# A change to a kernel

A Trainium2 kernel in raw Bass. Each change is traced through the code before it is run; then its result is given, and at the end why.

## The inputs

From the reference program:

~~~python
D_MODEL = 1024
BATCH = 1
SEQ = 256
DEPTH = 2
ATTN_WIDTH = D_MODEL // 2
HEAD_DIM = 64
N_ATTN_HEADS = ATTN_WIDTH // HEAD_DIM
DILATED_PATTERNS = ((128, 1), (512, 4), (2048, 16))
REL_BUCKETS = 32
REL_MAX_DISTANCE = 1024
SSM_WIDTH = D_MODEL - ATTN_WIDTH
SSM_GROUP = 16
SSM_GROUPS = SSM_WIDTH // SSM_GROUP
SSM_STATE = 64
STEP_MIN = 1e-3
STEP_MAX = 1e-1
PEER_HEADS = 8
PEER_KEYS = 128
PEER_EXPERTS = PEER_KEYS * PEER_KEYS
PEER_QUERY_DIM = 128
PEER_TOPK = 16
PEER_CHUNK = 128
EPS = 1e-6
NEG_INF = -1e30
kernel_name = "hybrid_dilated_attn_s5_peer_encoder"
_drawn_inputs = setup_inputs
def setup_inputs(seed: int = 0) -> dict:
    key = jax.random.key(seed)
    ks = jax.random.split(key, 24)
    f32 = jnp.float32
    def nrm(k, shape, scale):
        return jax.random.normal(k, shape, f32) * scale
    mix_in = 3 * ATTN_WIDTH + SSM_WIDTH
    ssm_shape = (DEPTH, 2, SSM_GROUPS, SSM_STATE)
    return {
        "x": nrm(ks[0], (BATCH, SEQ, D_MODEL), 1.0),
        "w_in": nrm(ks[1], (DEPTH, D_MODEL, mix_in), D_MODEL ** -0.5),
        "w_out": nrm(ks[2], (DEPTH, D_MODEL, D_MODEL), D_MODEL ** -0.5),
        "rel_bias": nrm(ks[3], (REL_BUCKETS, N_ATTN_HEADS), 0.5),
        "g_attn": 1.0 + nrm(ks[4], (DEPTH, ATTN_WIDTH), 0.05),
        "g_ssm": 1.0 + nrm(ks[5], (DEPTH, SSM_WIDTH), 0.05),
        "norm_mix": 1.0 + nrm(ks[6], (DEPTH, D_MODEL), 0.05),
        "norm_ffn": 1.0 + nrm(ks[7], (DEPTH, D_MODEL), 0.05),
        "lam_re": -0.5 + nrm(ks[8], ssm_shape, 0.01),
        "lam_im": math.pi * jnp.arange(SSM_STATE, dtype=f32) + nrm(ks[9], ssm_shape, 0.01),
        "log_step": jax.random.uniform(ks[10], (DEPTH, 2, SSM_GROUPS), f32,
                                       minval=math.log(STEP_MIN), maxval=math.log(STEP_MAX)),
        "b_re": nrm(ks[11], (DEPTH, 2, SSM_GROUPS, SSM_STATE, SSM_GROUP), (2 * SSM_GROUP) ** -0.5),
        "b_im": nrm(ks[12], (DEPTH, 2, SSM_GROUPS, SSM_STATE, SSM_GROUP), (2 * SSM_GROUP) ** -0.5),
        "c_re": nrm(ks[13], (DEPTH, 2, SSM_GROUPS, SSM_GROUP, SSM_STATE), (2 * SSM_STATE) ** -0.5),
        "c_im": nrm(ks[14], (DEPTH, 2, SSM_GROUPS, SSM_GROUP, SSM_STATE), (2 * SSM_STATE) ** -0.5),
        "d_skip": nrm(ks[15], (DEPTH, SSM_WIDTH), 1.0),
        "w_glu": nrm(ks[16], (DEPTH, SSM_WIDTH, 2 * SSM_WIDTH), SSM_WIDTH ** -0.5),
        "w_query": nrm(ks[17], (DEPTH, D_MODEL, PEER_HEADS * PEER_QUERY_DIM), D_MODEL ** -0.5),
        "sub_keys": nrm(ks[18], (DEPTH, 2, PEER_HEADS, PEER_KEYS, PEER_QUERY_DIM // 2),
                         (PEER_QUERY_DIM // 2) ** -0.5),
        "expert_u": nrm(ks[19], (DEPTH, PEER_EXPERTS, D_MODEL), D_MODEL ** -0.5),
        "expert_v": nrm(ks[20], (DEPTH, PEER_EXPERTS, D_MODEL), PEER_HEADS ** -0.5),
        "norm_final": 1.0 + nrm(ks[21], (D_MODEL,), 0.05),
    }
def setup_inputs(seed=0):
    import zlib
    import numpy as np
    out = dict(_drawn_inputs(seed))
    spreads = {}
    factors = {}
    for name, (base, spread) in spreads.items():
        noise = np.random.default_rng([zlib.crc32(name.encode()), seed]).standard_normal(out[name].shape)
        drawn = base * np.exp(spread * noise) if base else spread * noise
        out[name] = __import__('jax').numpy.asarray(drawn.astype(out[name].dtype))
    for name, factor in factors.items():
        out[name] = (out[name] * factor).astype(out[name].dtype)
    return out
~~~

## The kernel

This version passes the check below. Parts that the changes do not touch are left out, as marked.

~~~python
import concourse.bass as bass
from concourse import mybir
from contextlib import ExitStack
F32 = mybir.dt.float32
F32R = mybir.dt.float32r
U32 = mybir.dt.uint32
ALU = mybir.AluOpType
ACT = mybir.ActivationFunctionType
AX = mybir.AxisListType
P = 128
D = 1024
S = 256
DEPTH = 2
AW = 512
HD = 64
NH = 8
NQ = 4
DC = D // P
TT = S // P
NT = 8
PH = 8
PK = 128
TOPK = 16
EPS = 1e-6
ROUND = 12582912.0
GRID14 = 768.0
TWO_PI_A = 6.28125
TWO_PI_B = 0.0019353071795864769
INV_TWO_PI = 0.15915494309189535
TWO_PI_BELOW = 6.28318501
HALF_PI = 1.5707963267948966
LOWEST = -3.0e38
NCONST = 3 * P + 32
TOEP = 2 * S
EARLY = 32
HOT = 8
assert HOT * PK == D
def encoder(nc, x, w_in, w_out, w_glu, w_query, keys, expert_u, expert_v, rel_bias, gains,
            norm_final, ssm_par, ssm_b, ssm_c, consts, bucket_rows, out):
    ctx = ExitStack()
    with ctx:
        def sb(name, shape, dt=F32):
            return ctx.enter_context(nc.sbuf_tensor(name, shape, dt))
        def sem(name):
            return ctx.enter_context(nc.semaphore(name))
# ... lines 46 to 54 left out
        sel_T = sb("sel_T", [P, 3, S])
# ... lines 56 to 58 left out
        w_hl = [sb(f"w_hl{i}", [P, 2, S], F32R) for i in range(2)]
        u_raw = [sb(f"u_raw{i}", [P, DC, P]) for i in range(2)]
        v_raw_all = sb("v_raw", [P, 2 * D])
        v_raw = [v_raw_all[:, i * D:(i + 1) * D] for i in range(2)]
        u_all = v_raw_all[:, :].rearrange("p (q r t) -> p q r t", q=NQ, r=2)
        act_w = sb("act_w", [P, 2, S])
        hot1 = [v_raw[b][:, :].rearrange("p (j n) -> p j n", j=HOT) for b in range(2)]
        hot2 = [u_raw[b][:, :, :] for b in range(2)]
        arena = sb("arena", [P, PK * S])
        gates = arena[:, :].rearrange("p (c t) -> p c t", t=S)
        at = [0]
        def take(words):
            at[0] += words
            assert at[0] <= PK * S
            return arena[:, at[0] - words:at[0]]
        xs_f = take(TT * D)
        xs = xs_f.rearrange("p (a n) -> p a n", a=TT)
# ... lines 76 to 78 left out
        slots = take(4 * S)
        c_raw = slots[:, 0:NT * 2 * 32].rearrange("p (n r m) -> p n r m", n=NT, r=2)
        qT, kT = (slots[:, i * S:(i + 1) * S] for i in (2, 3))
        ssm = slots.rearrange("p (a n) -> p a n", a=TT)
        v_sb = take(TT * P).rearrange("p (a n) -> p a n", a=TT)
        attn = take(TT * AW).rearrange("p (a n) -> p a n", a=TT)
        assert at[0] >= EARLY * S
        hT_f = take(DC * S)
        hT = hT_f.rearrange("p (k t) -> p k t", k=DC)
        mixn = hT_f.rearrange("p (a n) -> p a n", a=TT)
        bias_f = take(NH * 3 * P)
        bias = bias_f.rearrange("p (h n) -> p h n", h=NH)
        big = at[0]
        tab = take(2 * NT * S).rearrange("p (s n t) -> p s n t", s=2, n=NT)
        turn_f = take(2 * 2 * S)
        turn = turn_f.rearrange("p (s r t) -> p s r t", s=2, r=2)
        turn2 = take(2 * 2 * S).rearrange("p (s r t) -> p s r t", s=2, r=2)
# ... lines 96 to 119 left out
        at[0] = big
        def again(words):
            return take(words)
# ... lines 123 to 134 left out
        pick = again(2 * TT * S).rearrange("p (b a i j) -> p b a i j", b=2, a=TT, i=TOPK)
        sel = again(3 * TT * PH * TOPK).rearrange("p (k a h j) -> p k a h j", k=3, a=TT, h=PH)
        gsum = again(TT * PH).rearrange("p (a h) -> p a h", a=TT)
        assert at[0] <= big + DC * D
        xb = xs
        gfin = arena[:, TT * D:TT * D + D]
        rel_sb = arena[0:33, 8192:8192 + NH]
        rows_sb = arena[0:33, 8704:8704 + TOEP]
        toep_sb = arena[0:NH, 9216:9216 + TOEP]
        ps = ctx.enter_context(nc.psum_tensor("ps", [P, 8, 512], F32))
        toep_d = nc.dram_tensor("toep_scratch", [NH, TOEP], F32, kind="Internal")
        x_d = nc.dram_tensor("x_scratch", [P, TT * D], F32, kind="Internal")
        s_const = sem("s_const")
        s_memset = sem("s_memset")
        s_xin = sem("s_xin")
# ... lines 150 to 152 left out
        s_toep_sb = sem("s_toep_sb")
        s_toep_d = sem("s_toep_d")
        s_gain = sem("s_gain")
        s_par = sem("s_par")
        s_bias = sem("s_bias")
# ... lines 158 to 161 left out
        s_tr = sem("s_tr")
        s_hT = sem("s_hT")
# ... lines 164 to 221 left out
        s_hot1 = sem("s_hot1")
        s_hot2 = sem("s_hot2")
        s_gated = sem("s_gated")
        s_hot_free = sem("s_hot_free")
        s_gmul = sem("s_gmul")
        s_gates = sem("s_gates")
# ... lines 228 to 241 left out
        block = ctx.enter_context(nc.Block())
        def col(ap, i, n=1):
            return ap[:, bass.ds(i, n)]
        def over(ap, n):
            return ap.unsqueeze(1).broadcast_to([ap.shape[0], n, ap.shape[1]])
        @block.sync
        def _(sp):
            sp.dma_start(cst[:, :], consts).then_inc(s_const, 16)
            sp.dma_start(xs, x.rearrange("(a p) n -> p a n", p=P)).then_inc(s_xin, 16)
            sp.wait_ge(s_relones, 1)
            sp.dma_start(rel_sb[0:32, :], rel_bias).then_inc(s_rel, 16)
            sp.dma_start(rows_sb, bucket_rows).then_inc(s_rel, 16)
            sp.wait_ge(s_toep_sb, 1)
            sp.dma_start(toep_d.ap(), toep_sb).then_inc(s_toep_d, 16)
            sp.wait_ge(s_toep_d, 16)
            overlap = bass.AP(toep_d, 0, [[1, P], [TOEP, NH], [1, 3 * P]])
            def load_u(l, c, s):
                sp.dma_start(u_raw[s][:, :, :], expert_u[bass.ds(l * PK + c, 1), :, :]
                             .rearrange("o p n -> (o p) n").rearrange("p (k n) -> p k n", k=DC)).then_inc(s_u_ld[s], 16)
            def load_v(l, c, s):
                sp.dma_start(v_raw[s][:, :], expert_v[bass.ds(l * PK + c, 1), :, :]
                             .rearrange("o p n -> (o p) n")).then_inc(s_v_ld[s], 16)
            with sp.Fori(0, DEPTH) as l:
                sp.wait_ge(s_layer, 1 + l)
                sp.dma_start(gain[:, :], gains[bass.ds(l, 1), :, :].rearrange("o p n -> (o p) n"))\
                    .then_inc(s_gain, 16)
                sp.dma_start(par, ssm_par[bass.ds(l, 1), :, :, :].rearrange("o p k n -> (o p) k n"))\
                    .then_inc(s_par, 16)
                sp.dma_start(bias, overlap).then_inc(s_bias, 16)
                for s in range(2):
                    load_u(l, s, s)
                def load_w(it, kind, n, signal):
                    sp.dma_start(w_slot[:, kind:kind + n, :, :],
                                 w_in[bass.ds(it, 1), :, kind * D:(kind + n) * D].rearrange("o p n -> (o p) n")
                                 .rearrange("p (m k n) -> p m k n", m=n, k=DC)).then_inc(signal, 16)
                def load_c(it):
                    sp.dma_start(c_raw, ssm_c[bass.ds(it, 1), :, :].rearrange("o p n -> (o p) n")
                                 .rearrange("p (n r m) -> p n r m", n=NT, r=2)).then_inc(s_c_ld, 16)
                def load_b(it, half):
                    sp.wait_ge(s_bu, NT * it + 4 + 4 * half)
                    n = NT * P
                    sp.dma_start(b_f[:, half * n:(half + 1) * n],
                                 ssm_b[bass.ds(it, 1), :, half * n:(half + 1) * n].rearrange("o p n -> (o p) n"))\
                        .then_inc(s_b_ld[half], 16)
                load_w(l * NQ, 3, 1, s_w_u)
                load_w(l * NQ, 0, 2, s_w_qk)
                load_w(l * NQ, 2, 1, s_w_v)
                load_c(l * NQ)
                with sp.Fori(0, NQ - 1) as q:
                    it = l * NQ + q
                    load_b(it, 0)
                    sp.wait_ge(s_proj, 3 * it + 4)
                    load_w(it + 1, 3, 1, s_w_u)
                    load_b(it, 1)
# ... lines 296 to 310 left out
                sp.wait_ge(s_x1, TT * (l + 1))
                sp.dma_start(x_d.ap(), xs_f).then_inc(s_spill, 16)
                def load_head(h, s):
                    ih = l * PH + h
                    sp.dma_start(wq_slot[:, s, :, :], w_query[bass.ds(ih, 1), :, :]
                                 .rearrange("o p n -> (o p) n").rearrange("p (k n) -> p k n", k=DC))\
                        .then_inc(s_wq[s], 16)
                    sp.dma_start(key_slot[:, s, :], keys[bass.ds(ih, 1), :, :]
                                 .rearrange("o p n -> (o p) n")).then_inc(s_wq[s], 16)
                def next_u(c, s):
                    sp.wait_ge(s_u_lo, l * PK + c - 1)
                    load_u(l, c, s)
                def next_v(c, s):
                    sp.wait_ge(s_v_lo, l * PK + c - 1)
                    load_v(l, c, s)
                for s in range(2):
                    load_head(s, s)
                with sp.Fori(0, PH // 2 - 1) as hp:
                    for s in range(2):
                        for j in range(4):
                            next_u(hp * 8 + s * 4 + j + 2, j % 2)
                        sp.wait_ge(s_sc, 1 + l * PH + hp * 2 + s + 1)
                        load_head(hp * 2 + s + 2, s)
                for j in range(8):
                    next_u(EARLY - 8 + j + 2, j % 2)
                sp.wait_ge(s_gates, 4 + (l + 1) * (S // 4))
                for s in range(2):
                    load_v(l, s, s)
                with sp.Fori(0, EARLY // 2) as i:
                    for s in range(2):
                        next_v(i * 2 + s + 2, s)
# ... lines 342 to 345 left out
                sp.wait_ge(s_wt, (l + 1) * PK)
                sp.dma_start(xs_f, x_d.ap()).then_inc(s_xback, 16)
            sp.wait_ge(s_layer, 1 + DEPTH)
            sp.dma_start(gfin, norm_final.partition_broadcast(P)).then_inc(s_gfin, 16)
# ... lines 350 to 353 left out
        def _(pe):
            pe.wait_ge(s_const, 16)
            pe.wait_ge(s_rel, 32)
            pe.matmul(ps[0:NH, 0, :], rel_sb, rows_sb, start=True, stop=True).then_inc(s_toep_mm, 1)
            def transposes(src, a, sem_done):
                for c in range(DC):
                    m = pe.transpose(ps[:, 2 * a + c // 4, (c % 4) * P:(c % 4 + 1) * P],
                                     src[:, a, c * P:(c + 1) * P], ident)
                    if c % 4 == 3:
                        m.then_inc(sem_done, 1)
            with pe.Fori(0, DEPTH) as l:
                pe.wait_ge(s_toep_sb, 1)
                for a in range(TT):
                    pe.wait_ge(s_xn, 4 * l + a + 1)
# ... lines 368 to 391 left out
                def b_product(q, n):
                    it = l * NQ + q
                    if n % 4 == 0:
                        pe.wait_ge(s_b_ld[n // 4 % 2], 16 * (it + n // NT + 1))
                    if n % NT == 0:
                        pe.wait_ge(s_u_sb, it + n // NT + 1)
                    pe.wait_ge(s_pp, it * NT + n + 1)
                    for r in range(2):
                        m = pe.matmul(ps[:, 5 + n % 2, r * S:(r + 1) * S], b_sb[:, n % NT, r, :],
                                      u_all[:, bass.ds(q + n // NT, 1), n % 2, :].rearrange("p o t -> p (o t)"),
                                      start=True, stop=True)
                    m.then_inc(s_bu, 1)
# ... lines 404 to 417 left out
                def scores(q, head):
                    it = l * NQ + q
                    pe.wait_ge(s_qk_sb, 1 + it + 1)
                    pe.wait_ge(s_attn, 1 + it)
                    for a in range(TT):
                        dst = ps[:, 2 + head, a * S:(a + 1) * S]
                        pe.matmul(dst, antiident, bias[:, bass.ds(q * 2 + head, 1), P - a * P:P - a * P + S]
                                  .rearrange("p o n -> p (o n)"), start=True, stop=False)
                        m = pe.matmul(dst, qT[head * HD:(head + 1) * HD, a * P:(a + 1) * P],
                                      kT[head * HD:(head + 1) * HD, :], start=False, stop=True)
                    m.then_inc(s_score, 1)
                def prob_transposes(q, head):
                    it = l * NQ + q
                    pe.wait_ge(s_exp, it * 2 + head + 1)
                    pe.wait_ge(s_pT, 1 + it * 2 + head)
                    for a in range(TT):
                        for b in range(TT):
                            o = a * S + b * P
                            m = pe.transpose(ps[:, 4, o:o + P], probs[:, 2 * head + a, b * P:(b + 1) * P],
                                             ident)
                    m.then_inc(s_ptr, 1)
                def values(q, head):
                    it = l * NQ + q
                    pe.wait_ge(s_v_sb, 1 + it + 1)
                    pe.wait_ge(s_pT, 1 + it * 2 + head + 1)
                    for a in range(TT):
                        s = 2 * head + a
                        for b in range(TT):
                            m = pe.matmul(ps[:, 2, s * HD:(s + 1) * HD], pT[:, a, b, :],
                                          v_sb[:, b, head * HD:(head + 1) * HD],
                                          start=(b == 0), stop=(b == TT - 1))
                    if head:
                        m.then_inc(s_pv, 1)
# ... lines 451 to 487 left out
                def w_out_half(a, half):
                    for k in range(DC):
                        m = pe.matmul(ps[:, 4 + 2 * a + half, :], mixT[:, k, a * P:(a + 1) * P],
                                      w_out_sb[:, k, half * 512:(half + 1) * 512],
                                      start=(k == 0), stop=(k == DC - 1))
                    m.then_inc(s_wo, 1)
# ... lines 494 to 507 left out
                transposes(xn, 1, s_tr)
                def up(c, s):
                    n = l * PK + c
                    pe.wait_ge(s_u_lo, n + 1)
                    pe.wait_ge(s_gelu, 2 + n - 1)
                    terms = ((0, 0), (0, 1), (1, 0))
                    for k in range(DC):
                        for j, (wp, hp_) in enumerate(terms):
                            m = pe.matmul(ps[:, 4 + s, 0:S], u_hl[s][:, wp, k, :], h_hl[:, hp_, k, :],
                                          start=(k == 0 and j == 0), stop=(k == DC - 1 and j == 2))
                    m.then_inc(s_u_mm, 1)
                def down(c, s, first=False, last=False):
                    n = l * PK + c
                    pe.wait_ge(s_v_lo, n + 1)
                    pe.wait_ge(s_wt, n + 1)
                    terms = ((0, 0), (0, 1), (1, 0))
                    for a in range(TT):
                        for j, (wp, vp) in enumerate(terms):
                            for half in range(2):
                                m = pe.matmul(ps[:, 2 * a + half, :], w_hl[s][:, wp, a * P:(a + 1) * P],
                                              v_hl[s][:, vp, half * 512:(half + 1) * 512],
                                              start=(first and j == 0), stop=(last and j == 2))
                    m.then_inc(s_v_mm, 1)
                with pe.Fori(0, PH // 2) as hp:
                    for s in range(2):
                        ih = l * PH + hp * 2 + s
                        if s == 0:
                            pe.wait_ge(s_hT, (2 * l + 2) * 4)
                        pe.wait_ge(s_wq[s], 32 * (l * (PH // 2) + hp + 1))
                        for k in range(DC):
                            m = pe.matmul(ps[:, 6, 0:S], wq_slot[:, s, k, :], hT[:, k, :],
# ... lines 539 to 547 left out
                                m = pe.matmul(ps[:, half, a * PK:(a + 1) * PK],
                                              qh[half * 64:half * 64 + 64, a * P:(a + 1) * P],
                                              key_slot[half * 64:half * 64 + 64, s, :], start=True, stop=True)
                        m.then_inc(s_sc, 1)
                        for j in range(2):
                            up(hp * 8 + s * 4 + j + 2, j)
                pe.wait_ge(s_sel, l + 1)
                for k in range(3):
                    for a in range(TT):
                        m = pe.transpose(ps[:, 2 + k // 2, (k % 2) * S + a * P:(k % 2) * S + (a + 1) * P],
                                         sel[:, k, a, :, :].rearrange("p h j -> p (h j)"), ident)
                m.then_inc(s_seltr, 1)
                with pe.Fori(0, S // 16) as i:
                    pe.wait_ge(s_selT, l + 1)
                    for j in range(16):
                        if j % 4 == 0:
                            pe.wait_ge(s_gates, (l * (S // 16) + i) * 4 + j // 4 + 1)
                        if j % HOT == 0:
                            batch = (l * (S // 16) + i) * 2 + j // HOT
                            pe.wait_ge(s_hot2, batch + 1)
                            pe.wait_ge(s_gated, batch + 1)
                        m = pe.matmul(ps[:, j // 4, (j % 4) * P:(j % 4 + 1) * P], hot2[j // HOT][:, j % HOT, :],
                                      hot1[j // HOT][:, j % HOT, :], start=True, stop=True)
                        if j % 4 == 3:
                            m.then_inc(s_hot_free, 1)
                down(0, 0, first=True)
                down(1, 1)
                with pe.Fori(0, EARLY // 2 - 1) as i:
                    for s in range(2):
                        down(i * 2 + s + 2, s)
                up(EARLY, 0)
                with pe.Fori(0, (PK - EARLY) // 2 - 1) as i:
                    up(i * 2 + EARLY + 1, 1)
                    down(i * 2 + EARLY, 0)
                    up(i * 2 + EARLY + 2, 0)
                    down(i * 2 + EARLY + 1, 1)
                up(PK - 1, 1)
                down(PK - 2, 0)
                down(PK - 1, 1, last=True)
        @block.scalar
        def _(act):
            def fenced():
                act.activation(fence[0:1, 0:1], fence[0:1, 1:2], ACT.Copy)
            act.wait_ge(s_toep_mm, 1)
            act.activation(toep_sb, ps[0:NH, 0, :], ACT.Copy).then_inc(s_toep_sb, 1)
            act.wait_ge(s_memset, 1)
            def squares(src, n, j, scratch):
                return act.activation(scratch[:, 0:n], src, ACT.Square, accum_out=stat[:, j:j + 1])
            with act.Fori(0, DEPTH) as l:
                act.wait_ge(s_xin, 16)
                act.wait_ge(s_layer, 1 + l)
                for a in range(TT):
                    squares(xs[:, a, :], D, a, turn_f)
                    act.drain()
                    act.activation(stat[:, 2 + a:3 + a], stat[:, a:a + 1], ACT.Sqrt, bias=eps_c,
                                   scale=1.0 / D).then_inc(s_rms, 1)
                act.wait_ge(s_par, 16 * (l + 1))
                act.activation(sm[:, 0, :], par[:, 2, :], ACT.Exp).then_inc(s_p1, 1)
                act.wait_ge(s_p2, l + 1)
# ... lines 607 to 612 left out
                def angles(q, half):
                    tiles = slice(half * NT // 2, (half + 1) * NT // 2)
                    act.wait_ge(s_turns, 2 * (l * NQ + q) + half + 1)
                    act.activation(tab[:, 1, tiles, :], tab[:, 0, tiles, :], ACT.Abs)
                    act.drain()
                    act.activation(tab[:, 0, tiles, :], tab[:, 0, tiles, :], ACT.Sin, scale=TWO_PI_BELOW)
                    act.activation(tab[:, 1, tiles, :], tab[:, 1, tiles, :], ACT.Sin, scale=-TWO_PI_BELOW,
                                   bias=half_pi_c).then_inc(s_tab, 1)
                def copy_u(q):
                    act.drain()
                    act.wait_ge(s_proj, 3 + 3 * (l * NQ + q) + 1)
                    fenced()
                    for r, src in enumerate((ps[:, 1, S:2 * S], ps[:, 1, S:2 * S][:, ::-1])):
                        m = act.activation(u_all[:, bass.ds(q, 1), r, :].rearrange("p o t -> p (o t)"), src, ACT.Copy)
                    m.then_inc(s_u_sb, 1)
                def copy_qk(q):
                    act.wait_ge(s_proj, 3 + 3 * (l * NQ + q) + 2)
                    act.activation(qT, ps[:, 0, 0:S], ACT.Copy, scale=HD ** -0.5)
                    act.activation(kT, ps[:, 0, S:2 * S], ACT.Copy).then_inc(s_qk_sb, 1)
                def copy_v(q):
                    act.wait_ge(s_proj, 3 + 3 * (l * NQ + q) + 3)
                    act.wait_ge(s_pv, 1 + l * NQ + q)
                    act.activation(v_sb, ps[:, 1, 0:S].rearrange("p (a n) -> p a n", a=TT), ACT.Copy)\
                        .then_inc(s_v_sb, 1)
                def copy_c(q):
                    it = l * NQ + q
                    act.wait_ge(s_c_tmp, 1 + it + 1)
                    act.wait_ge(s_y, 2 + it * NT)
                    act.activation(c_sb[:, 0, :, :], c_tmp[:, 0, :, :], ACT.Copy)
                    act.activation(c_sb[:, 1, :, :], c_tmp[:, 0, :, :], ACT.Copy, scale=-1.0)
                    act.activation(c_sb[:, 2, :, :], c_tmp[:, 2, :, :], ACT.Copy).then_inc(s_c, 1)
# ... lines 644 to 682 left out
                for a in range(TT):
# ... lines 684 to 689 left out
                    act.activation(stat[:, 20 + 2 * a:22 + 2 * a], stat[:, 16 + 2 * a:18 + 2 * a], ACT.Sqrt,
                                   bias=eps_c, scale=1.0 / AW).then_inc(s_rms, 1)
                def high_u(c, s, pair):
                    act.wait_ge(s_u_ld[s], 16 * (l * (PK // 2) + pair + 1))
                    act.wait_ge(s_u_mm, 2 + l * PK + c - 1)
                    act.activation(u_hl[s][:, 0, :, :], u_raw[s][:, :, :], ACT.Copy).then_inc(s_u_hi, 1)
                high_u(0, 0, 0)
                high_u(1, 1, 0)
# ... lines 698 to 706 left out
                def high_v(c, s, pair):
                    act.wait_ge(s_v_ld[s], 16 * (l * (PK // 2) + pair + 1))
                    act.wait_ge(s_v_mm, 2 + l * PK + c - 1)
                    act.activation(v_hl[s][:, 0, :], v_raw[s][:, :], ACT.Copy).then_inc(s_v_hi, 1)
                def gelu_early(c, s):
                    act.drain()
                    act.wait_ge(s_u_mm, 2 + l * PK + c + 1)
                    fenced()
                    act.activation(gates[:, bass.ds(c, 1), :].rearrange("p o t -> p (o t)"), ps[:, 4 + s, 0:S],
                                   ACT.Gelu).then_inc(s_gelu, 1)
                def gelu(c, s):
                    n = l * PK + c
                    act.wait_ge(s_u_mm, 2 + n + 1)
                    act.wait_ge(s_wt, n - 1)
                    act.activation(act_w[:, s, :], ps[:, 4 + s, 0:S], ACT.Gelu).then_inc(s_gelu, 1)
                with act.Fori(0, PH // 2) as hp:
                    for s in range(2):
# ... lines 724 to 734 left out
                        act.activation(sc, ps[:, 0:2, 0:S].rearrange("p b (a n) -> p b a n", a=TT), ACT.Copy)\
                            .then_inc(s_sc_sb, 1)
                        for j in range(2):
                            c = hp * 8 + s * 4 + j + 2
                            gelu_early(c, j)
                            high_u(c + 2, j, hp * 4 + s * 2 + 2)
                act.wait_ge(s_topd, l + 1)
                act.activation(sel[:, 2, :, :, :], sel[:, 2, :, :, :], ACT.Exp).then_inc(s_gexp, 1)
                act.wait_ge(s_seltr, l + 1)
                act.activation(sel_T[:, 0:2, :], ps[:, 2, :].rearrange("p (k t) -> p k t", k=2), ACT.Copy)
                act.activation(sel_T[:, 2, :], ps[:, 3, 0:S], ACT.Copy).then_inc(s_selT, 1)
                with act.Fori(0, S // 16) as i:
                    for j in range(4):
                        act.drain()
                        act.wait_ge(s_gmul, (l * (S // 16) + i) * 4 + j + 1)
                        fenced()
                        act.activation(gates[:, EARLY:PK, bass.ds(i * 16 + j * 4, 4)],
                                       ps[:, j, :].rearrange("p (t c) -> p c t", c=PK)[:, EARLY:PK, :],
                                       ACT.Copy).then_inc(s_gates, 1)
                high_v(0, 0, 0)
                high_v(1, 1, 0)
# ... lines 756 to 773 left out
            act.drain()
            act.activation(stat[:, 2:4], stat[:, 0:2], ACT.Sqrt, bias=eps_c, scale=1.0 / D).then_inc(s_rms, 1)
        @block.vector
        def _(dve):
            dve.memset(rel_sb, 1.0).then_inc(s_relones, 1)
            dve.memset(fence[:, :], 0.0)
            dve.memset(eps_c, EPS)
# ... lines 781 to 791 left out
            def tt(o, a, b, op):
                return dve.tensor_tensor(o, a, b, op)
            with dve.Fori(0, DEPTH) as l:
                def normed(a, count):
                    dve.wait_ge(s_rms, count)
                    dve.reciprocal(stat[:, 4 + a:5 + a], stat[:, 2 + a:3 + a])
                    dve.drain()
                    dve.tensor_scalar(xn[:, a, :], xs[:, a, :], stat[:, 4 + a:5 + a], None, ALU.mult)\
                        .then_inc(s_xn, 1)
                def gained(dst, a, g, transposed, count, done):
                    for j in range(2):
                        dve.wait_ge(transposed, count + 2 * a + j + 1)
                        tt(dst[:, 4 * j:4 * j + 4, a * P:(a + 1) * P],
                           ps[:, 2 * a + j, :].rearrange("p (c t) -> p c t", c=4),
                           g[:, 4 * j:4 * j + 4].unsqueeze(2).broadcast_to([P, 4, P]), ALU.mult).then_inc(done, 1)
# ... lines 807 to 835 left out
                def wide(i):
                    return sm[:, i, :].unsqueeze(2).broadcast_to([P, n_all, 32])
# ... lines 838 to 890 left out
                def two(j, n):
                    return over(tab[:, j, n % NT, :], 2)
                def turn_in(q, n):
                    s, it = n % 2, l * NQ + q
                    if n % 4 == 0:
                        dve.wait_ge(s_tab, 2 * it + n // 4 + 1)
                    dve.wait_ge(s_bu, NT + it * NT + n + 1)
                    dve.wait_ge(s_drive, it * NT + n + 1)
                    src = ps[:, 5 + s, :].rearrange("p (r t) -> p r t", r=2)
                    tt(turn[:, s, :, :], src, two(1, n), ALU.mult)
                    tt(turn2[:, s, :, :], src, two(0, n), ALU.mult).then_inc(s_pp, 1)
                def scan(q, n):
                    s, it = n % 2, l * NQ + q
                    dve.wait_ge(s_drive, 2 + it * NT + n + 1)
                    dve.wait_ge(s_y, it * NT + n + 1)
                    r_all = col(mag, q * NT + n).broadcast_to([P, S])
                    for r in range(2):
                        dve.tensor_tensor_scan(state[:, s, r, :], r_all, drive[:, s, r, :], 0.0,
                                               ALU.mult, ALU.add).then_inc(s_state, 1)
                    dve.wait_ge(s_state, 4 + 2 * (it * NT + n + 1))
                    tt(outs[:, s, :, :], state[:, s, :, :], two(0, n), ALU.mult).then_inc(s_outs, 1)
                def row_max(q, head):
                    dve.wait_ge(s_score, (l * NQ + q) * 2 + head + 1)
                    dve.tensor_reduce(stat[:, 8 + 2 * head:10 + 2 * head],
                                      ps[:, 2 + head, :].rearrange("p (a n) -> p a n", a=TT), AX.X, ALU.max,
                                      negate=True).then_inc(s_max, 1)
                def attn_out(q):
                    dve.wait_ge(s_pv, 1 + l * NQ + q + 1)
                    dve.reciprocal(stat[:, 24:28], stat[:, 12:16])
                    dve.drain()
                    for s in range(4):
                        m = dve.tensor_scalar(attn[:, s % 2, bass.ds((q * 2 + s // 2) * HD, HD)],
                                              ps[:, 2, s * HD:(s + 1) * HD], stat[:, 24 + s:25 + s], None,
                                              ALU.mult)
                    m.then_inc(s_attn, 1)
# ... lines 926 to 955 left out
                def gated_mix(a):
                    dve.wait_ge(s_sig, l * TT + a + 1)
                    tt(ssm[:, a, :], ps[:, 2 * a, :], ssm[:, a, :], ALU.mult).then_inc(s_ssm, 1)
                    dve.wait_ge(s_rms, 6 * l + 2 + a + 1)
                    r = 20 + 2 * a
                    dve.reciprocal(stat[:, r:r + 2], stat[:, r:r + 2])
                    dve.drain()
                    dve.tensor_scalar(mixn[:, a, 0:AW], attn[:, a, :], stat[:, r:r + 1], None, ALU.mult)
                    dve.tensor_scalar(mixn[:, a, AW:D], ssm[:, a, :], stat[:, r + 1:r + 2], None, ALU.mult)\
                        .then_inc(s_mixn, 1)
                def add_x(a, half):
                    dve.wait_ge(s_wo, 4 * l + 2 * a + half + 1)
                    o = xs[:, a, half * 512:(half + 1) * 512]
                    m = tt(o, o, ps[:, 4 + 2 * a + half, :], ALU.add)
                    if half:
                        m.then_inc(s_x1, 1)
                def low_h(a):
                    dve.wait_ge(s_hhi, TT * l + a + 1)
                    cols = slice(a * P, (a + 1) * P)
                    tt(h_hl[:, 1, :, cols], hT[:, :, cols], h_hl[:, 0, :, cols].bitcast(F32), ALU.subtract)\
                        .then_inc(s_hlo, 1)
# ... lines 977 to 1044 left out
                dve.drain()
                dve.reciprocal(gsum, gsum)
                dve.drain()
                tt(sel[:, 2, :, :, :], sel[:, 2, :, :, :], gsum.unsqueeze(3).broadcast_to([P, TT, PH, TOPK]),
                   ALU.mult).then_inc(s_sel, 1)
                def hot_rows(i, b):
                    n = (l * (S // 16) + i) * 2 + b
                    t = i * 16 + b * HOT
                    for j, (rows, done) in enumerate(((hot1, s_hot1), (hot2, s_hot2))):
                        dve.wait_ge(s_hot_free, 2 * n + 2)
                        tt(rows[b], over(iota, HOT),
                           sel_T[:, j, bass.ds(t, HOT)].unsqueeze(2).broadcast_to([P, HOT, PK]),
                           ALU.is_equal).then_inc(done, 1)
                def gate_early(i, b):
                    for g in (2 * b, 2 * b + 1):
                        dve.wait_ge(s_hot_free, 4 + (l * (S // 16) + i) * 4 + g + 1)
                        place = gates[:, 0:EARLY, bass.ds(i * 16 + g * 4, 4)]
                        tt(place, place, ps[:, g, :].rearrange("p (t c) -> p c t", c=PK)[:, 0:EARLY, :],
                           ALU.mult).then_inc(s_gmul, 1)
                dve.wait_ge(s_selT, l + 1)
                dve.memset(fence[:, 2:3], 0.0)
                dve.wait_ge(s_u_lo, l * PK + EARLY + 2)
                dve.wait_ge(s_gelu, 2 + l * PK + EARLY)
                hot_rows(0, 0)
                with dve.Fori(0, S // 16 - 1) as i:
                    hot_rows(i, 1)
                    gate_early(i, 0)
                    hot_rows(i + 1, 0)
                    gate_early(i, 1)
                hot_rows(S // 16 - 1, 1)
                gate_early(S // 16 - 1, 0)
                gate_early(S // 16 - 1, 1)
                def low_v(c, s):
                    dve.wait_ge(s_v_hi, l * PK + c + 1)
                    tt(v_hl[s][:, 1, :], v_raw[s][:, :], v_hl[s][:, 0, :].bitcast(F32), ALU.subtract)\
                        .then_inc(s_v_lo, 1)
                def weights_early(c, s):
                    dve.wait_ge(s_v_mm, 2 + l * PK + c - 1)
                    g = gates[:, bass.ds(c, 1), :].rearrange("p o t -> p (o t)")
                    dve.tensor_scalar(w_hl[s][:, 0, :], g, 1.0, None, ALU.mult)
                    dve.drain()
                    tt(w_hl[s][:, 1, :], g, w_hl[s][:, 0, :].bitcast(F32), ALU.subtract).then_inc(s_wt, 1)
                def weights(c, s):
                    n = l * PK + c
                    dve.wait_ge(s_gelu, 2 + n + 1)
                    dve.wait_ge(s_v_mm, 2 + n - 1)
                    g = gates[:, bass.ds(c, 1), :].rearrange("p o t -> p (o t)")
                    tt(w_hl[s][:, 0, :], act_w[:, s, :], g, ALU.mult)
                    tt(act_w[:, s, :], act_w[:, s, :], g, ALU.mult)
                    dve.drain()
                    tt(w_hl[s][:, 1, :], act_w[:, s, :], w_hl[s][:, 0, :].bitcast(F32), ALU.subtract)\
                        .then_inc(s_wt, 1)
# ... lines 1097 to 1102 left out
                with dve.Fori(0, (PK - EARLY) // 2 - 1) as i:
                    dve.wait_ge(s_gates, 4 + (l + 1) * (S // 4))
                    for s in range(2):
                        c = i * 2 + s + EARLY
# ... lines 1107 to 1127 left out
        def _(pool):
            def tt(o, a, b, op):
                return pool.tensor_tensor(o, a, b, op)
            def low_u(l, c, s):
                pool.wait_ge(s_u_hi, l * PK + c + 1)
                tt(u_hl[s][:, 1, :, :], u_raw[s][:, :, :], u_hl[s][:, 0, :, :].bitcast(F32), ALU.subtract)\
                    .then_inc(s_u_lo, 1)
            with pool.Fori(0, DEPTH) as l:
                def c_terms(q):
                    it = l * NQ + q
                    def f(i):
                        return sm[:, i, bass.ds(q * NT, NT)].unsqueeze(2).broadcast_to([P, NT, 32])
                    cre, cim = c_raw[:, :, 0, :], c_raw[:, :, 1, :]
                    pool.drain()
                    pool.wait_ge(s_coef, l + 1)
                    pool.wait_ge(s_c_ld, 16 * (it + 1))
                    pool.wait_ge(s_c, 1 + it)
                    tt(fence[:, 3:4], fence[:, 4:5], fence[:, 4:5], ALU.add)
                    tt(c_tmp[:, 0, :, :], cre, f(17), ALU.mult)
# ... lines 1147 to 1152 left out
                def drives(q, n):
                    s, it = n % 2, l * NQ + q
                    pool.wait_ge(s_pp, 2 + it * NT + n + 1)
                    pool.wait_ge(s_state, 2 * (it * NT + n) + 2)
                    tt(drive[:, s, 0, :], turn[:, s, 0, :], turn2[:, s, 1, :], ALU.add)
                    tt(drive[:, s, 1, :], turn[:, s, 1, :], turn2[:, s, 0, :], ALU.subtract).then_inc(s_drive, 1)
                def turn_out(q, n):
                    it = l * NQ + q
                    pool.wait_ge(s_state, 4 + 2 * (it * NT + n + 1))
                    pool.wait_ge(s_y, it * NT + n + 1)
                    tt(outc[:, n % 2, :, :], state[:, n % 2, :, :], over(tab[:, 1, n % NT, :], 2), ALU.mult)\
                        .then_inc(s_outc, 1)
                def mix_block(q, more):
                    for n in range(1, NT + 1 if more else NT):
                        if n + 1 < NT or more:
                            drives(q, n + 1)
                        turn_out(q, n)
                        if n == 5 and more:
                            c_terms(q + 1)
# ... lines 1172 to 1176 left out
                    mix_block(q, True)
                mix_block(NQ - 1, False)
                with pool.Fori(0, EARLY // 2 + 1) as i:
                    for s in range(2):
                        low_u(l, i * 2 + s, s)
                with pool.Fori(0, S // 16) as i:
                    for b in range(2):
                        pool.drain()
                        pool.wait_ge(s_hot1, (l * (S // 16) + i) * 2 + b + 1)
                        tt(fence[:, 3:4], fence[:, 4:5], fence[:, 4:5], ALU.add)
                        tt(hot1[b], hot1[b], sel_T[:, 2, bass.ds(i * 16 + b * HOT, HOT)].unsqueeze(2)
                           .broadcast_to([P, HOT, PK]), ALU.mult).then_inc(s_gated, 1)
                with pool.Fori(0, (PK - EARLY) // 2 - 1) as i:
                    for s in range(2):
                        low_u(l, i * 2 + s + EARLY + 2, s)
def kernel(x, w_in, w_out, rel_bias, g_attn, g_ssm, norm_mix, norm_ffn, lam_re, lam_im, log_step,
# ... lines 1193 to 1197 left out
    L = DEPTH
    def lay(a, shape, perm, to):
        return np.ascontiguousarray(np.asarray(a).reshape(shape).transpose(perm).reshape(to))
    def columns(a, n):
        return np.asarray(a).reshape(L, n, P).transpose(0, 2, 1)
# ... lines 1203 to 1212 left out
    def per_state(a):
        return np.asarray(a).reshape(L, 2, NQ, 4, 2, 64).transpose(0, 4, 5, 2, 3, 1).reshape(L, P, 32)
# ... lines 1215 to 1250 left out
    args = [nc.dram_tensor(f"in_{k}", a.shape, mybir.dt.from_np(a.dtype), kind="ExternalInput").ap()
            for k, a in ins.items()]
    args.append(nc.dram_tensor("out_x", (S, D), F32, kind="ExternalOutput").ap())
# ... lines 1254 to 1257 left out
~~~

## The check

Each version is built for the chip and then run in the instruction-level simulator with its race detector on. The run must end, and the outputs must be finite and agree with the reference within bounds. A version can fail by a data race, a semaphore race, a deadlock, NaN or inf, wrong values, a read of memory that it has not written, or a refusal by the build. The simulator fills memory that was never written with NaN and refuses most reads of bytes that still belong to an earlier tile. The race detector takes semaphore waits and drains, with what follows from them, as order. Queue order serves between TensorE's matmuls and transposes, except in the row-tile case below; on another engine it does not order a compute instruction's write after an earlier compute instruction's read, whatever the distance. It also counts as data races, when nothing orders them, two engines on one PSUM bank and 32-partition quadrant, reads included; two matmuls from different row tiles of one tiling mode into one bank and quadrant; and two Pool instructions in which different Q7 cores both read or both write the same 16 partitions, the cores being counted from each operand's start partition. A wait on an engine's compute instruction covers its earlier compute instructions. Most reads of SBUF or PSUM bytes last written under another tensor's name are refused, padding included.

## Change 1, to the kernel above

~~~diff
--- before.py
+++ after.py
@@ -32,9 +32,11 @@
 LOWEST = -3.0e38
 NCONST = 3 * P + 32
 TOEP = 2 * S
-EARLY = 32
-HOT = 8
-assert HOT * PK == D
+WITH_HEADS = 4 * PH
+EARLY = WITH_HEADS + 4
+HOT = 4
+BATCHES = 4
+assert HOT * BATCHES * PK == 2 * D
 def encoder(nc, x, w_in, w_out, w_glu, w_query, keys, expert_u, expert_v, rel_bias, gains,
             norm_final, ssm_par, ssm_b, ssm_c, consts, bucket_rows, out):
     ctx = ExitStack()
@@ -62,8 +64,9 @@
         v_raw = [v_raw_all[:, i * D:(i + 1) * D] for i in range(2)]
         u_all = v_raw_all[:, :].rearrange("p (q r t) -> p q r t", q=NQ, r=2)
         act_w = sb("act_w", [P, 2, S])
-        hot1 = [v_raw[b][:, :].rearrange("p (j n) -> p j n", j=HOT) for b in range(2)]
-        hot2 = [u_raw[b][:, :, :] for b in range(2)]
+        hot1 = [v_raw[b // 2][:, b % 2 * HOT * PK:(b % 2 + 1) * HOT * PK].rearrange("p (j n) -> p j n", j=HOT)
+                for b in range(BATCHES)]
+        hot2 = [u_raw[b // 2][:, b % 2 * HOT:(b % 2 + 1) * HOT, :] for b in range(BATCHES)]
         arena = sb("arena", [P, PK * S])
         gates = arena[:, :].rearrange("p (c t) -> p c t", t=S)
         at = [0]
@@ -82,10 +85,11 @@
         ssm = slots.rearrange("p (a n) -> p a n", a=TT)
         v_sb = take(TT * P).rearrange("p (a n) -> p a n", a=TT)
         attn = take(TT * AW).rearrange("p (a n) -> p a n", a=TT)
-        assert at[0] >= EARLY * S
+        assert at[0] >= WITH_HEADS * S
         hT_f = take(DC * S)
         hT = hT_f.rearrange("p (k t) -> p k t", k=DC)
         mixn = hT_f.rearrange("p (a n) -> p a n", a=TT)
+        assert at[0] >= EARLY * S
         bias_f = take(NH * 3 * P)
         bias = bias_f.rearrange("p (h n) -> p h n", h=NH)
         big = at[0]
@@ -138,9 +142,9 @@
         assert at[0] <= big + DC * D
         xb = xs
         gfin = arena[:, TT * D:TT * D + D]
-        rel_sb = arena[0:33, 8192:8192 + NH]
-        rows_sb = arena[0:33, 8704:8704 + TOEP]
-        toep_sb = arena[0:NH, 9216:9216 + TOEP]
+        rows_sb = sel_T[0:33, 0:2, :].rearrange("p k t -> p (k t)")
+        rel_sb = sel_T[0:33, 2, 0:NH]
+        toep_sb = act_w[0:NH, :, :].rearrange("p k t -> p (k t)")
         ps = ctx.enter_context(nc.psum_tensor("ps", [P, 8, 512], F32))
         toep_d = nc.dram_tensor("toep_scratch", [NH, TOEP], F32, kind="Internal")
         x_d = nc.dram_tensor("x_scratch", [P, TT * D], F32, kind="Internal")
@@ -246,14 +250,12 @@
             return ap.unsqueeze(1).broadcast_to([ap.shape[0], n, ap.shape[1]])
         @block.sync
         def _(sp):
+            for a in range(TT):
+                sp.dma_start(xs[:, a, :], x[a * P:(a + 1) * P, :]).then_inc(s_xin, 16)
             sp.dma_start(cst[:, :], consts).then_inc(s_const, 16)
-            sp.dma_start(xs, x.rearrange("(a p) n -> p a n", p=P)).then_inc(s_xin, 16)
             sp.wait_ge(s_relones, 1)
             sp.dma_start(rel_sb[0:32, :], rel_bias).then_inc(s_rel, 16)
             sp.dma_start(rows_sb, bucket_rows).then_inc(s_rel, 16)
-            sp.wait_ge(s_toep_sb, 1)
-            sp.dma_start(toep_d.ap(), toep_sb).then_inc(s_toep_d, 16)
-            sp.wait_ge(s_toep_d, 16)
             overlap = bass.AP(toep_d, 0, [[1, P], [TOEP, NH], [1, 3 * P]])
             def load_u(l, c, s):
                 sp.dma_start(u_raw[s][:, :, :], expert_u[bass.ds(l * PK + c, 1), :, :]
@@ -267,9 +269,6 @@
                     .then_inc(s_gain, 16)
                 sp.dma_start(par, ssm_par[bass.ds(l, 1), :, :, :].rearrange("o p k n -> (o p) k n"))\
                     .then_inc(s_par, 16)
-                sp.dma_start(bias, overlap).then_inc(s_bias, 16)
-                for s in range(2):
-                    load_u(l, s, s)
                 def load_w(it, kind, n, signal):
                     sp.dma_start(w_slot[:, kind:kind + n, :, :],
                                  w_in[bass.ds(it, 1), :, kind * D:(kind + n) * D].rearrange("o p n -> (o p) n")
@@ -285,8 +284,12 @@
                         .then_inc(s_b_ld[half], 16)
                 load_w(l * NQ, 3, 1, s_w_u)
                 load_w(l * NQ, 0, 2, s_w_qk)
+                load_c(l * NQ)
                 load_w(l * NQ, 2, 1, s_w_v)
-                load_c(l * NQ)
+                sp.wait_ge(s_toep_d, 16)
+                sp.dma_start(bias, overlap).then_inc(s_bias, 16)
+                for s in range(2):
+                    load_u(l, s, s)
                 with sp.Fori(0, NQ - 1) as q:
                     it = l * NQ + q
                     load_b(it, 0)
@@ -331,8 +334,8 @@
                             next_u(hp * 8 + s * 4 + j + 2, j % 2)
                         sp.wait_ge(s_sc, 1 + l * PH + hp * 2 + s + 1)
                         load_head(hp * 2 + s + 2, s)
-                for j in range(8):
-                    next_u(EARLY - 8 + j + 2, j % 2)
+                for c in range(WITH_HEADS - 8, EARLY):
+                    next_u(c + 2, c % 2)
                 sp.wait_ge(s_gates, 4 + (l + 1) * (S // 4))
                 for s in range(2):
                     load_v(l, s, s)
@@ -551,6 +554,8 @@
                         m.then_inc(s_sc, 1)
                         for j in range(2):
                             up(hp * 8 + s * 4 + j + 2, j)
+                for j in range(EARLY - WITH_HEADS):
+                    up(WITH_HEADS + j, j % 2)
                 pe.wait_ge(s_sel, l + 1)
                 for k in range(3):
                     for a in range(TT):
@@ -559,29 +564,26 @@
                 m.then_inc(s_seltr, 1)
                 with pe.Fori(0, S // 16) as i:
                     pe.wait_ge(s_selT, l + 1)
-                    for j in range(16):
-                        if j % 4 == 0:
-                            pe.wait_ge(s_gates, (l * (S // 16) + i) * 4 + j // 4 + 1)
-                        if j % HOT == 0:
-                            batch = (l * (S // 16) + i) * 2 + j // HOT
-                            pe.wait_ge(s_hot2, batch + 1)
-                            pe.wait_ge(s_gated, batch + 1)
-                        m = pe.matmul(ps[:, j // 4, (j % 4) * P:(j % 4 + 1) * P], hot2[j // HOT][:, j % HOT, :],
-                                      hot1[j // HOT][:, j % HOT, :], start=True, stop=True)
-                        if j % 4 == 3:
-                            m.then_inc(s_hot_free, 1)
+                    for b in range(BATCHES):
+                        batch = (l * (S // 16) + i) * BATCHES + b
+                        pe.wait_ge(s_gates, batch + 1)
+                        pe.wait_ge(s_hot2, batch + 1)
+                        pe.wait_ge(s_gated, batch + 1)
+                        for j in range(HOT):
+                            m = pe.matmul(ps[:, b, j * P:(j + 1) * P], hot2[b][:, j, :], hot1[b][:, j, :],
+                                          start=True, stop=True)
+                        m.then_inc(s_hot_free, 1)
+                for s in range(2):
+                    up(EARLY + s, s)
                 down(0, 0, first=True)
                 down(1, 1)
                 with pe.Fori(0, EARLY // 2 - 1) as i:
                     for s in range(2):
                         down(i * 2 + s + 2, s)
-                up(EARLY, 0)
                 with pe.Fori(0, (PK - EARLY) // 2 - 1) as i:
-                    up(i * 2 + EARLY + 1, 1)
-                    down(i * 2 + EARLY, 0)
-                    up(i * 2 + EARLY + 2, 0)
-                    down(i * 2 + EARLY + 1, 1)
-                up(PK - 1, 1)
+                    for s in range(2):
+                        down(i * 2 + EARLY + s, s)
+                        up(i * 2 + EARLY + s + 2, s)
                 down(PK - 2, 0)
                 down(PK - 1, 1, last=True)
         @block.scalar
@@ -590,13 +592,15 @@
                 act.activation(fence[0:1, 0:1], fence[0:1, 1:2], ACT.Copy)
             act.wait_ge(s_toep_mm, 1)
             act.activation(toep_sb, ps[0:NH, 0, :], ACT.Copy).then_inc(s_toep_sb, 1)
+            act.wait_ge(s_toep_sb, 1)
+            act.dma_start(toep_d.ap(), toep_sb).then_inc(s_toep_d, 16)
             act.wait_ge(s_memset, 1)
             def squares(src, n, j, scratch):
                 return act.activation(scratch[:, 0:n], src, ACT.Square, accum_out=stat[:, j:j + 1])
             with act.Fori(0, DEPTH) as l:
-                act.wait_ge(s_xin, 16)
                 act.wait_ge(s_layer, 1 + l)
                 for a in range(TT):
+                    act.wait_ge(s_xin, 16 * (a + 1))
                     squares(xs[:, a, :], D, a, turn_f)
                     act.drain()
                     act.activation(stat[:, 2 + a:3 + a], stat[:, a:a + 1], ACT.Sqrt, bias=eps_c,
@@ -738,6 +742,10 @@
                             c = hp * 8 + s * 4 + j + 2
                             gelu_early(c, j)
                             high_u(c + 2, j, hp * 4 + s * 2 + 2)
+                for j in range(EARLY - WITH_HEADS):
+                    c = WITH_HEADS + j
+                    gelu_early(c, j % 2)
+                    high_u(c + 2, j % 2, c // 2 + 1)
                 act.wait_ge(s_topd, l + 1)
                 act.activation(sel[:, 2, :, :, :], sel[:, 2, :, :, :], ACT.Exp).then_inc(s_gexp, 1)
                 act.wait_ge(s_seltr, l + 1)
@@ -1048,32 +1056,31 @@
                 tt(sel[:, 2, :, :, :], sel[:, 2, :, :, :], gsum.unsqueeze(3).broadcast_to([P, TT, PH, TOPK]),
                    ALU.mult).then_inc(s_sel, 1)
                 def hot_rows(i, b):
-                    n = (l * (S // 16) + i) * 2 + b
-                    t = i * 16 + b * HOT
+                    n = (l * (S // 16) + i) * BATCHES + b
                     for j, (rows, done) in enumerate(((hot1, s_hot1), (hot2, s_hot2))):
-                        dve.wait_ge(s_hot_free, 2 * n + 2)
+                        dve.wait_ge(s_hot_free, n + 1)
                         tt(rows[b], over(iota, HOT),
-                           sel_T[:, j, bass.ds(t, HOT)].unsqueeze(2).broadcast_to([P, HOT, PK]),
+                           sel_T[:, j, bass.ds(i * 16 + b * HOT, HOT)].unsqueeze(2).broadcast_to([P, HOT, PK]),
                            ALU.is_equal).then_inc(done, 1)
                 def gate_early(i, b):
-                    for g in (2 * b, 2 * b + 1):
-                        dve.wait_ge(s_hot_free, 4 + (l * (S // 16) + i) * 4 + g + 1)
-                        place = gates[:, 0:EARLY, bass.ds(i * 16 + g * 4, 4)]
-                        tt(place, place, ps[:, g, :].rearrange("p (t c) -> p c t", c=PK)[:, 0:EARLY, :],
-                           ALU.mult).then_inc(s_gmul, 1)
+                    dve.wait_ge(s_hot_free, BATCHES + (l * (S // 16) + i) * BATCHES + b + 1)
+                    place = gates[:, 0:EARLY, bass.ds(i * 16 + b * HOT, HOT)]
+                    tt(place, place, ps[:, b, :].rearrange("p (t c) -> p c t", c=PK)[:, 0:EARLY, :],
+                       ALU.mult).then_inc(s_gmul, 1)
                 dve.wait_ge(s_selT, l + 1)
                 dve.memset(fence[:, 2:3], 0.0)
                 dve.wait_ge(s_u_lo, l * PK + EARLY + 2)
                 dve.wait_ge(s_gelu, 2 + l * PK + EARLY)
                 hot_rows(0, 0)
+                hot_rows(0, 1)
                 with dve.Fori(0, S // 16 - 1) as i:
-                    hot_rows(i, 1)
-                    gate_early(i, 0)
-                    hot_rows(i + 1, 0)
-                    gate_early(i, 1)
-                hot_rows(S // 16 - 1, 1)
-                gate_early(S // 16 - 1, 0)
-                gate_early(S // 16 - 1, 1)
+                    for b in range(BATCHES):
+                        hot_rows(i + (b + 2) // BATCHES, (b + 2) % BATCHES)
+                        gate_early(i, b)
+                for b in range(BATCHES):
+                    if b < 2:
+                        hot_rows(S // 16 - 1, b + 2)
+                    gate_early(S // 16 - 1, b)
                 def low_v(c, s):
                     dve.wait_ge(s_v_hi, l * PK + c + 1)
                     tt(v_hl[s][:, 1, :], v_raw[s][:, :], v_hl[s][:, 0, :].bitcast(F32), ALU.subtract)\
@@ -1180,9 +1187,9 @@
                     for s in range(2):
                         low_u(l, i * 2 + s, s)
                 with pool.Fori(0, S // 16) as i:
-                    for b in range(2):
+                    for b in range(BATCHES):
                         pool.drain()
-                        pool.wait_ge(s_hot1, (l * (S // 16) + i) * 2 + b + 1)
+                        pool.wait_ge(s_hot1, (l * (S // 16) + i) * BATCHES + b + 1)
                         tt(fence[:, 3:4], fence[:, 4:5], fence[:, 4:5], ALU.add)
                         tt(hot1[b], hot1[b], sel_T[:, 2, bass.ds(i * 16 + b * HOT, HOT)].unsqueeze(2)
                            .broadcast_to([P, HOT, PK]), ALU.mult).then_inc(s_gated, 1)
~~~

### Trace

1. Hunks in diff order.
- Constants: `EARLY` 32→36, `HOT` 8→4, `BATCHES` 4.
- `hot1`/`hot2`: four half-slot views of `v_raw` and `u_raw`.
- Arena asserts: gates columns 32..35 may enter `hT`.
- `rows_sb`, `rel_sb` move into `sel_T`; `toep_sb` moves into `act_w`.
- SP start: `xs` arrives by two DMAs on `s_xin`; the toep store leaves SP.
- SP layer: `bias`, `load_u` and `load_c` move; `next_u` runs to 37.
- PE: four extra `up`, the hot loop by `BATCHES`, and `up(36)`, `up(37)` before the early downs.
- ACT: it issues the toep DMA, waits on `s_xin` per half, and runs four extra `gelu_early`/`high_u` pairs.
- DVE: `hot_rows` and `gate_early` by batch.
- Pool: gating by batch.

2. Hot views. For b=0..3, `v_raw[b // 2]` columns are 0:512, 512:1024, 0:512, 512:1024, and `hot2` takes j 0:4, 4:8 of each `u_raw`. The views are disjoint, keep the parent tensors' names, and 4·128 = 512 words fits `(j n)`. The assert 4·4·128 = 2048 = 2D holds.

3. Do gates columns 32..35 overwrite live data? They are words 8192..9215. By the two asserts they lie at or below the end of `hT`, so `bias` is untouched. `hT` is read by PE for the head queries. `gelu_early(32)` waits `s_u_mm >= 2 + l*PK + 33`, met by `up(32)`, which PE issues after the last head's matmuls. A wait on an engine's compute instruction covers its earlier compute instructions, so those reads are done. DVE's `low_h` read feeds `h_hl`, which every `up` multiplies; the wait between them is in unprinted lines, and `up(0)` already needed it. ACT's own earlier accesses are followed by `act.drain()` in `gelu_early`. This closes for the printed lines.

4. Counts for the extra experts. `next_u` runs c=24..35, loading 26..37, and the head loop loads 2..25, so there is no gap. `high_u(c + 2, j % 2, c // 2 + 1)` at c=32 gives expert 34, pair 17; at c=35 it gives 37, pair 18: correct. Pool runs `EARLY // 2 + 1` = 19 trips, so `low_u` covers 0..37, matching `s_u_lo >= l*PK + 38` before `hot2` overwrites `u_raw`. DVE also waits for gelu 35.

5. Hot loop values, layer 0. The old `2 * n + 2` with two increments per batch fits an initial credit of 4, as the old `4 + ...` in `gate_early` shows. New: `hot_rows` waits n+1. At n=0 that is 1 ≤ 4; at n=4 it is 5, met by batch 0's matmuls; at n=63 it is 64, batch 59 done. Slot n−4 is therefore free. PE waits `s_gates >= batch + 1`: batch 4 needs 5, the copy of group 0 from bank 0. `gate_early` waits 4+n+1, batch n done. ACT's unchanged wait `s_gmul >= 4i+j+1` matches one increment per batch.

6. Can DVE deadlock by running two batches ahead? At i=0: `hot_rows(0,2)`, `gate_early(0,0)`, `hot_rows(0,3)`, `gate_early(0,1)`, `hot_rows(1,0)` waiting for batch 0, `gate_early(0,2)`, `hot_rows(1,1)`, `gate_early(0,3)`. All waits point backwards. The tail builds (15,2), gates 0, builds (15,3), then gates 1, 2 and 3. Pool's `hot1[b]` product waits `s_hot1`; DVE rewrites that slot only after the PE matmul that waited on `s_gated`. PE fills bank b while DVE and ACT use other banks, and bank b returns to PE only after `s_gates`.

7. PE tail order. Old: up(E), up(E+1), down(E), up(E+2), down(E+1). New: up(36), up(37), the early downs, then down(36), up(38), down(37), up(39). The steady sequence is the same. Could `up(37)` before `down(0)` stall? It waits `s_u_lo >= 38` and gelu 35, both already met. It writes bank 5, while the downs write 0..3. Trips (128−36)/2−1 = 45 end with up(127), then down(126), down(127). `down(0)` waits `s_v_lo`, whose load follows SP's full `s_gates` wait, so ACT has left banks 0..3.

8. Toep buffers. DVE memsets `rel_sb` in `sel_T`; SP writes rows 0:32 after `s_relones`; `rows_sb` fills partitions 0:33; PE waits `s_rel >= 32`, which is the sum of both DMAs. `toep_sb` is written by ACT, and ACT waits `s_toep_sb` before its DMA, which is the completion wait. SP waits `s_toep_d` before `bias` and before `load_u`, so `high_u`, and everything later on ACT that writes `act_w`, follows the DMA's read. PE transposes still wait `s_toep_sb`, so bank 0 is free.

9. Moved loads. `load_c`, `bias` and `load_u` all still follow `sp.wait_ge(s_layer, 1 + l)`, and `bias` and `load_u` are ahead of the `q` loop on SP. Their semaphores are unshared with neighbours: `s_c_ld`, `s_bias`, `s_u_ld[s]`.

10. The `xs` input. SP issues `sp.dma_start(xs[:, a, :], ...).then_inc(s_xin, 16)` for a=0 and a=1 with no wait between. ACT does `act.wait_ge(s_xin, 16 * (a + 1))`, so at a=0 it waits for 16 and reads `xs[:, 0, :]` in `squares`. Can only DMA 0 supply that 16? Both are in flight on one queue and one semaphore. The Trainium skill's DMA page says a DMA's 16 are separate increments from engines that finish independently, that completion is not FIFO per issuing engine, and that two DMAs in flight sharing one semaphore can pass the lower wait before the first has landed. A count of 16 may be 9 from DMA 0 and 7 from DMA 1, or all of DMA 1.

11. Does anything else order the two? No wait sits between the issues. `s_layer >= 1` comes from engine setup; no printed wait of SP makes it depend on the first load. The old code had one DMA and a wait for 16, with no ambiguity. Elsewhere a wait either takes the full sum (`s_rel` 32, `s_wq[s]` 32) or has a semaphore per slot (`s_u_ld[s]`, `s_b_ld[half]`). The a=1 wait for 32 is sound. The a=0 wait is one that different increments can meet, and the read of `xs[:, 0, :]` behind it is unordered with DMA 0's write.

12. Weighing. The hot-batch counts, the arena growth and the PE reordering close on printed lines; the ACT and SP tails are partly unseen but face the same steady order. The fault left is the `s_xin` wait of 16 with two DMAs outstanding, at the very start of the kernel and on every schedule. The data race on `xs` follows from it, so the semaphore race should be named first. The forecast is a semaphore race.

Verdict before the run: it fails with a semaphore race (chance of passing: 17 in 100).

### Result

The version passed the check.

## Why change 1 passed

A near version failed with a data race:

~~~text
RaceCondition: Single-core race (core 0)
WRITE(arena) without proper synchronization with prior op READ(arena) that updates s_toep_d to 16, but this WRITE only waited on s_toep_d >= 0. The prior op is SDMA packets on HWDGE queue of Activation (qActDynamicHW) engines 0,1,2,3,4,5,6,7 (#0 on engine 0).
Prior Instruction I-1979 : ACT DMACopy wait:S[s_toep_sb]>=1 out=[dt.float32@toep_scratch_set:[[512, 8], [1, 512]]] in=[dt.float32@arena_set+9216:[[32768, 8], [1, 512]]] queue=qActDynamicHW mode=Copy oob_is_err=True cce_op=AluOpType.bypass single_packet=False ant_dge_precooked=True  update:S[s_toep_d]+=16
[cut]
~~~

From that version to this one:

~~~diff
--- before.py
+++ after.py
@@ -143,7 +143,7 @@
         xb = xs
         gfin = arena[:, TT * D:TT * D + D]
-        rel_sb = arena[0:33, 8192:8192 + NH]
-        rows_sb = arena[0:33, 8704:8704 + TOEP]
-        toep_sb = arena[0:NH, 9216:9216 + TOEP]
+        rows_sb = sel_T[0:33, 0:2, :].rearrange("p k t -> p (k t)")
+        rel_sb = sel_T[0:33, 2, 0:NH]
+        toep_sb = act_w[0:NH, :, :].rearrange("p k t -> p (k t)")
         ps = ctx.enter_context(nc.psum_tensor("ps", [P, 8, 512], F32))
         toep_d = nc.dram_tensor("toep_scratch", [NH, TOEP], F32, kind="Internal")
~~~

It could most easily have broken at the source buffer of the new DMA, `act.dma_start(toep_d.ap(), toep_sb)`. In the near version `toep_sb` was `arena[0:NH, 9216:9216 + TOEP]`. The message names that DMACopy as the prior READ, at `arena_set+9216`, and an arena WRITE that waited on `s_toep_d >= 0`. The part printed does not name the writer. Likely it is a layer-0 write to `hT`; of the two toep signals, PE's transposes before it wait on `s_toep_sb`, not on the DMA's `s_toep_d`.

The rule is the detector's: this write needs a wait that covers the DMA's earlier read. In the kernel before change 1, SP waited on `s_toep_d` before every layer load, so what waits on `gain` was likely covered. Change 1 moves that wait behind the weight loads.

The line that keeps this version right is `toep_sb = act_w[0:NH, :, :]`. The first printed writer of `act_w` after the toep copy is `gelu`. It waits on `s_u_mm`, whose `up` waits on `s_u_lo`, then `s_u_hi`, then `s_u_ld`, and SP issues `load_u` after `sp.wait_ge(s_toep_d, 16)`. `rows_sb` and `rel_sb` in `sel_T` are read by the PE matmul behind `s_toep_mm`, long before `sel_T` is rewritten.

The trace in hindsight. Step 11 decided wrongly: "The a=0 wait is one that different increments can meet". It took the page's hazard for the checker's verdict without testing that. The pass shows only that the detector accepts `act.wait_ge(s_xin, 16 * (a + 1))`; likely because ACT waits on `s_toep_mm` first, PE's matmul behind it waits on `s_const`, and SP issues the `consts` DMA behind both `xs` DMAs on the same queue and the same 16 engines.

On the chip the page's hazard of two DMAs sharing a semaphore stands where no other wait covers both, not run: 9 plus 7 can make 16; here the wait on `s_const`, reached through `s_toep_mm`, likely covers both. But step 10's "all of DMA 1" is false. Both halves span 128 partitions, so 16 engines each, and an engine's strongly ordered increment lands after its earlier writes; 16 from the second DMA would mean 32. Step 12's "on every schedule" is false too, since ACT waits on `s_toep_mm`, behind `s_const`, before it reaches the `s_xin` wait.

Step 8 closed the real risk through `load_u`, but never asked why `toep_sb` had to leave `arena`. The second fault that step 12 named, the race on `xs`, rests on the same `s_xin` wait and was not reported.

To carry over. When a store moves to another queue and the wait on it moves later, follow each later writer of its source buffer back to that wait. Two same-queue DMAs in flight together on one semaphore, waited for in part, are a page hazard unless an earlier wait already covers both, as one on a later DMA of that queue on the same engines does.
